# A change to a kernel

A Trainium2 kernel in Tile for eight cores. Each change is traced through the code before it is run; then its result is given, and at the end why.

## The inputs

From the reference program:

~~~python
D_MODEL = 2048
BATCH = 1
SEQ = 256
DEPTH = 2
CHUNK = 64
N_MIXERS = 2
HEAD_DIM = 64
N_HEADS = D_MODEL // HEAD_DIM
N_KV_HEADS = N_HEADS // 8
GROUP = N_HEADS // N_KV_HEADS
WINDOW = 128
WINDOW_CHUNKS = WINDOW // CHUNK
QKV_DIM = (N_HEADS + 2 * N_KV_HEADS) * HEAD_DIM
ROPE_THETA = 10000.0
LRU_WIDTH = D_MODEL
GATE_BLOCKS = 8
GATE_BLOCK_W = LRU_WIDTH // GATE_BLOCKS
CONV_WIDTH = 4
LRU_C = 8.0
D_FF = 4 * D_MODEL
NORM_EPS = 1e-6
NEG_INF = -1e30
kernel_name = "hybrid_swa_sink_rglru_sqrelu_trunk"
_drawn_inputs = setup_float32
def setup_float32(seed: int = 0) -> dict:
    key = jax.random.key(0)
    ks = iter(jax.random.split(key, 32))
    n_a = (DEPTH + N_MIXERS - 1) // N_MIXERS
    n_b = DEPTH // N_MIXERS
    f32 = jnp.float32
    def nrm(shape, fan_in):
        return jax.random.normal(next(ks), shape, f32) * (fan_in ** -0.5)
    def small(shape, s=0.01):
        return jax.random.normal(next(ks), shape, f32) * s
    x = jax.random.normal(next(ks), (BATCH, SEQ, D_MODEL), f32)
    mix_norm = 1.0 + small((DEPTH, D_MODEL), 0.05)
    mlp_norm = 1.0 + small((DEPTH, D_MODEL), 0.05)
    final_norm = 1.0 + small((D_MODEL,), 0.05)
    a_w_qkv = nrm((n_a, D_MODEL, QKV_DIM), D_MODEL)
    a_b_qkv = small((n_a, QKV_DIM))
    a_sinks = jax.random.normal(next(ks), (n_a, N_HEADS), f32) * 0.5
    a_w_o = nrm((n_a, N_HEADS * HEAD_DIM, D_MODEL), N_HEADS * HEAD_DIM)
    a_b_o = small((n_a, D_MODEL))
    b_w_in = nrm((n_b, D_MODEL, 2 * LRU_WIDTH), D_MODEL)
    b_b_in = small((n_b, 2 * LRU_WIDTH))
    b_conv_w = nrm((n_b, CONV_WIDTH, LRU_WIDTH), CONV_WIDTH)
    b_conv_b = small((n_b, LRU_WIDTH))
    b_gate_a_w = nrm((n_b, GATE_BLOCKS, GATE_BLOCK_W, GATE_BLOCK_W), GATE_BLOCK_W)
    b_gate_a_b = small((n_b, LRU_WIDTH))
    b_gate_x_w = nrm((n_b, GATE_BLOCKS, GATE_BLOCK_W, GATE_BLOCK_W), GATE_BLOCK_W)
    b_gate_x_b = small((n_b, LRU_WIDTH))
    u = jax.random.uniform(next(ks), (n_b, LRU_WIDTH), f32, 0.9, 0.999)
    base = u ** (1.0 / LRU_C)
    b_lambda = jnp.log(base) - jnp.log1p(-base)
    b_w_out = nrm((n_b, LRU_WIDTH, D_MODEL), LRU_WIDTH)
    b_b_out = small((n_b, D_MODEL))
    mlp_w_up = nrm((DEPTH, D_MODEL, D_FF), D_MODEL)
    mlp_w_down = nrm((DEPTH, D_FF, D_MODEL), D_FF)
    return {"x": x, "mix_norm": mix_norm, "mlp_norm": mlp_norm, "final_norm": final_norm,
            "a_w_qkv": a_w_qkv, "a_b_qkv": a_b_qkv, "a_sinks": a_sinks, "a_w_o": a_w_o, "a_b_o": a_b_o,
            "b_w_in": b_w_in, "b_b_in": b_b_in, "b_conv_w": b_conv_w, "b_conv_b": b_conv_b,
            "b_gate_a_w": b_gate_a_w, "b_gate_a_b": b_gate_a_b, "b_gate_x_w": b_gate_x_w,
            "b_gate_x_b": b_gate_x_b, "b_lambda": b_lambda, "b_w_out": b_w_out, "b_b_out": b_b_out,
            "mlp_w_up": mlp_w_up, "mlp_w_down": mlp_w_down}
def setup_float32(seed=0):
    import zlib
    import numpy as np
    out = dict(_drawn_inputs(seed))
    spreads = {}
    factors = {'a_b_qkv': 3.539,
     'a_sinks': 8.0,
     'a_b_o': 3.611,
     'b_b_in': 3.978,
     'b_conv_b': 3.937,
     'b_gate_a_b': 64.0,
     'b_gate_x_b': 29.208,
     'b_b_out': 8.0}
    for name, (base, spread) in spreads.items():
        noise = np.random.default_rng([zlib.crc32(name.encode()), seed]).standard_normal(out[name].shape)
        drawn = base * np.exp(spread * noise) if base else spread * noise
        out[name] = __import__('jax').numpy.asarray(drawn.astype(out[name].dtype))
    for name, factor in factors.items():
        out[name] = (out[name] * factor).astype(out[name].dtype)
    return out
def setup_inputs():
    return {k: jnp.asarray(v).astype(jnp.bfloat16) for k, v in setup_float32(0).items()}
~~~

## The kernel

This version passes the check below. Parts that the changes do not touch are left out, as marked.

~~~python
import numpy as np
import ml_dtypes
import concourse.bass as bass
import concourse.tile as tile
from concourse import mybir
BF = mybir.dt.bfloat16
F32 = mybir.dt.float32
ALU = mybir.AluOpType
ACT = mybir.ActivationFunctionType
AX = mybir.AxisListType
D = 2048
KT = D // 128
T = 128
DIMS8 = ("core_a", "core_b", "hbm")
def input_shard_spec():
    return {
        "mlp_norm": (None, DIMS8),
        "a_sinks": (None, DIMS8),
        "a_w_o": (None, None, DIMS8),
        "a_b_o": (None, DIMS8),
        "b_conv_w": (None, None, DIMS8),
        "b_conv_b": (None, DIMS8),
# ... lines 23 to 32 left out
def _rope_tables():
    half = 32
    freqs = 10000.0 ** (-np.arange(half, dtype=np.float32) / half)
    ang = np.arange(256, dtype=np.float32)[:, None] * freqs[None, :].astype(np.float32)
    c, s = np.cos(ang), np.sin(ang)
    return np.concatenate([c, c, -s, s], axis=1).astype(np.float32)
def kernel(tc: tile.TileContext, ins: dict, outs: list) -> None:
    nc = tc.nc
    out = outs[0]
    groups = [list(range(8))]
    pe, dve, act, pool = nc.tensor, nc.vector, nc.scalar, nc.gpsimd
    rope_dram = nc.inline_tensor(_rope_tables(), name="rope_tab")
    ident_dram = nc.inline_tensor(np.eye(128).astype(ml_dtypes.bfloat16), name="ident_bf")
    identf_dram = nc.inline_tensor(np.eye(128).astype(np.float32), name="ident_f")
    bk = np.zeros((2, 256), np.float32)
    bk[0, 0:128] = 1.0
    bk[1, 128:256] = 1.0
    blk_dram = nc.inline_tensor(bk.astype(ml_dtypes.bfloat16), name="blk_ones")
# ... lines 51 to 56 left out
    ):
        pid_sp = nc.sync.partition_id()
        pid_gp = nc.gpsimd.partition_id()
        Ff = [[sb.tile([128, 2048], BF, name=f"F{i}_{t}") for t in range(2)] for i in range(2)]
        Fb = [[Ff[i][t][:, 0:2048].rearrange("p (r f) -> p r f", r=8) for t in range(2)] for i in range(2)]
        ssq_src = [[sb.tile([128, 1], F32, name=f"qs{i}_{t}") for t in range(2)] for i in range(6)]
        ssq_fin = [sb.tile([128, 24], F32, name=f"qf{t}") for t in range(2)]
        ssq_dst = [[sb.tile([128, 8], F32, name=f"qd{i}_{t}") for t in range(2)] for i in range(3)]
        shared = [f[:] for fl in Ff for f in fl] + [q[:] for ql in ssq_dst for q in ql] + [q[:] for q in ssq_fin]
        SYNC = mybir.DependencyInfo(mybir.DependencyClass.Sync, mybir.DependencyReason.DATA)
        chain = []
        pending = []
        def wload(out_ap, in_ap, after=None):
            d = nc.sync.dma_start(out=out_ap, in_=in_ap)
            if len(chain) >= 3:
                tc.add_manual_dep(d.ins, chain[-3].ins.name, SYNC, reason="limits the loads in flight")
            if after is not None:
                tc.add_manual_dep(d.ins, after.ins.name, SYNC, reason="lets the exchange go first")
            chain.append(d)
        def loads(n, after=None):
            for _ in range(min(n, len(pending))):
                pending.pop(0)(after)
                after = None
        xt = [sb.tile([128, D], BF, name=f"x{t}", tag=f"y{t}") for t in range(2)]
        x = ins["x"]
        g0row = sb.tile([16, 128], BF, name="g0row")
        ident = sb.tile([128, 128], BF, name="ident")
        identf = sb.tile([128, 128], F32, name="identf")
        wq = wp.tile([128, KT, 256], BF, name="wq", tag="wA")
        wkv = [wp.tile([128, KT, 64], BF, name=f"wkv{i}") for i in range(2)]
        wqv = ins["a_w_qkv"][0].rearrange("(k p) c -> p k c", p=128)
        bqkv = sb.tile([128, 384], BF, name="bqkv")
        bq = ins["a_b_qkv"]
        rope2 = sb.tile([128, 2, 128], F32, name="rope2")
        rope = [rope2[:, t, :] for t in range(2)]
        sink = sb.tile([128, 4], BF, name="sink")
        NR = 26
        prow = sb.tile([NR, 128], BF, name="prow")
        xs2 = sb.tile([128, 2, 256], BF, name="xs2")
        xs = [xs2[:, t, :] for t in range(2)]
        mask = sb.tile([128, 1024], BF, name="mask")
        pool.memset(mask[:], 0.0)
        pool.memset(mask[0:1, 0:64], 1.0)
        pool.memset(mask[32:33, 64:128], 1.0)
        pool.memset(mask[0:1, 128:640].rearrange("p (h k) -> p h k", h=4)[:, :, 64:128], -1e30)
        m192 = mask[:, 640:1024].rearrange("p (h k) -> p h k", h=2)
        pool.memset(m192[0:1, :, 128:192], -1e30)
        pool.memset(m192[32:33, :, 0:64], -1e30)
        hot = sb.tile([128, 512], BF, name="hot")
        dve.memset(hot[:], 0.0)
        ones_bf = sb.tile([128, 1], BF, name="ones_bf")
        pool.memset(ones_bf[:], 1.0)
        ones_f = sb.tile([128, 128], F32, name="ones_f")
        pool.memset(ones_f[:], 1.0)
        epsb = sb.tile([128, 1], F32, name="epsb")
        pool.memset(epsb[:], 1e-6)
        kz = [sb.tile([128, 2, 128], BF, name=f"kz{t}") for t in range(2)]
        vz = [sb.tile([128, 2, 128], BF, name=f"vz{t}") for t in range(2)]
        vhi = sb.tile([64, 2, 128], BF, name="vhi")
# ... lines 116 to 121 left out
        def kv_load(i):
            nc.sync.dma_start(out=wkv[i][:], in_=wqv[:, :, bass.ds((pid_sp // 2) * 64 + 2048 + 256 * i, 64)])
# ... lines 124 to 133 left out
        wo = wp.tile([128, KT, 256], BF, name="wo", tag="wo")
        def col_loads(w, view):
            for i in range(2):
                pending.append(lambda a, i=i: wload(w[:, 8 * i:8 * i + 8, :], view[:, 8 * i:8 * i + 8, :], a))
        col_loads(wo, ins["a_w_o"][0].rearrange("(k p) c -> p k c", p=128))
        def prow_load(r, ap, n=2):
            pool.dma_start(out=prow[r:r + n, :], in_=ap)
        def rows(ap):
            return ap.rearrange("(j p) -> j p", p=128)
        pool.dma_start(out=xs2[:], in_=x[0, :, bass.ds(pid_gp * 256, 256)].rearrange("(t p) c -> p t c", p=128))
        prow_load(0, ins["mix_norm"][1, bass.ds(pid_gp * 256, 256)].rearrange("(j p) -> j p", p=128))
        prow_load(2, ins["mlp_norm"].rearrange("l (j p) -> (l j) p", p=128), 4)
        prow_load(6, rows(ins["a_b_o"][0, :]))
        prow_load(8, ins["b_b_in"][0, bass.ds(pid_gp * 256, 256)].rearrange("(j p) -> j p", p=128))
        prow_load(10, ins["b_b_in"][0, bass.ds(pid_gp * 256 + 2048, 256)].rearrange("(j p) -> j p", p=128))
        prow_load(12, ins["b_conv_w"][0].rearrange("w (j p) -> (w j) p", p=128), 8)
        prow_load(20, rows(ins["b_conv_b"][0, :]))
        grow = sb.tile([2, 2, 128], BF, name="grow")
        blk = sb.tile([2, 256], BF, name="blk")
        pool.dma_start(out=grow[:, 0, :], in_=rows(ins["b_gate_a_b"][0, :]))
        pool.dma_start(out=grow[:, 1, :], in_=rows(ins["b_gate_x_b"][0, :]))
        pool.dma_start(out=blk[:], in_=blk_dram[:, :])
        prow_load(22, rows(ins["b_lambda"][0, :]))
        prow_load(24, rows(ins["b_b_out"][0, :]))
        up = [[None] * 8, [None] * 8]
        dn = [[None] * 4, [None] * 4]
        def up_load(l, i, tag):
            v = ins["mlp_w_up"][l].rearrange("(k p) c -> p k c", p=128)
            b, q = i // 4, i % 4
            def go(a):
                pl = sb if tag.startswith("x") else wp
                up[l][i] = pl.tile([128, 4, 512], BF, name=f"up{l}_{i}", tag=tag)
                wload(up[l][i][:], v[:, 4 * q:4 * q + 4, 512 * b:512 * b + 512], a)
            pending.append(go)
        def dn_load(l, c, tag):
            v = ins["mlp_w_down"][l].rearrange("(m p) c -> p m c", p=128)
            def go(a, i):
                if i == 0:
                    dn[l][c] = wp.tile([128, 8, 512], BF, name=f"dn{l}_{c}", tag=tag)
                wload(dn[l][c][:, 4 * i:4 * i + 4, :], v[:, 4 * i:4 * i + 4, 512 * c:512 * c + 512], a)
            for i in range(2):
                pending.append(lambda a, i=i: go(a, i))
# ... lines 176 to 180 left out
        wins = {}
        def win_load(a, i, c):
            if c not in wins:
                wins[c] = wp.tile([128, KT, 256], BF, name=f"win{c}", tag=("wB", "wA")[c])
            wload(wins[c][:, 8 * i:8 * i + 8, :],
                  wiv[:, 8 * i:8 * i + 8, bass.ds(pid_sp * 256 + 2048 * c, 256)], a)
# ... lines 187 to 189 left out
        gaw = wp.tile([128, 2, 256], BF, name="gaw")
        gxw = wp.tile([128, 2, 256], BF, name="gxw")
        pending.append(lambda a: wload(gaw[:], ins["b_gate_a_w"][0, 0].rearrange("(k p) c -> p k c", p=128), a))
        pending.append(lambda a: wload(gxw[:], ins["b_gate_x_w"][0, 0].rearrange("(k p) c -> p k c", p=128), a))
        wout = wp.tile([128, KT, 256], BF, name="wout")
# ... lines 195 to 204 left out
        fgs = sb.tile([128, 256], BF, name="fgs")
        pool.dma_start(out=fgs[:], in_=ins["final_norm"][bass.ds(pid_gp * 256, 256)].unsqueeze(0).broadcast_to([128, 256]))
        pool.dma_start(out=identf[:], in_=identf_dram[:, :])
        g0 = sb.tile([128, 16], F32, name="g0")
        def const_g0():
            pg = psm.tile([128, 16], BF, name="pg", tag="s")
            pe.transpose(pg[:], g0row[:], ident[0:16, 0:16])
            dve.tensor_copy(g0[:], pg[:])
        def mmt(name):
            return pm.tile([128, 512], F32, name=name, tag="m")
        with tc.collective(replica_groups=groups, shared_outs=shared, sems=64) as cc:
            sem_i = [0]
            def send(dst, src, pattern, kind):
                s = cc.sems[sem_i[0]]
                sem_i[0] += 1
                inc = cc.remote_dma_broadcast_einops(dst, src, remote_sem=s, **{kind: pattern})
                cc.wait_inc(s, inc, acquire=[dst])
            last = [None]
            def gather_j(i, t, j, src):
                send(Fb[i][t][:, :, j * 128:(j + 1) * 128], src[:, j * 128:(j + 1) * 128], "R p f -> S p R f", "repeat")
            def gather(dst, src):
                send(dst, src[:], "R p f -> S p R f", "repeat")
            def alltoall(dst, src):
                send(dst, src, "R p S f -> S p R f", "rearrange")
            xgT = [sb.tile([128, KT, T], BF, name=f"xgT{t}", tag=f"xg{t}") for t in range(2)]
            qst = {}
            def qkv_stats(t):
                junk = tp.tile([128, D], BF, name="junk", tag="junk", bufs=1)
                ssq = tp.tile([128, 1], F32, name="ssq0", tag="ssq0")
                act.activation(junk[:], xt[t][:], ACT.Square, accum_out=ssq[:])
                lnv = tp.tile([128, 1], F32, name="lnv", tag="lnv")
                act.activation(lnv[:], ssq[:], ACT.Ln, scale=1.0 / D, bias=epsb[:])
                s1 = tp.tile([128, 1], F32, name="s1", tag="s1", bufs=2)
                act.activation(s1[:], lnv[:], ACT.Exp, scale=-0.5)
                qst[t] = s1
            def qkv_trans(t, b, half=None):
                for s in (range(2) if half is None else (half,)):
                    pt = psm.tile([128, 4, 128], BF, name="pt", tag="s")
                    k0 = b * 8 + s * 4
                    for i in range(4):
                        pe.transpose(pt[:, i, :], xt[t][:, (k0 + i) * 128:(k0 + i + 1) * 128], ident[:])
                    dve.tensor_tensor(xgT[t][:, k0:k0 + 4, :], pt[:],
                                      g0[:, k0:k0 + 4].unsqueeze(2).broadcast_to([128, 4, 128]), ALU.mult)
            def warm(n):
                pw = mmt("warm")
                for i in range(n):
                    pe.matmul(pw[:], hot[:, 0:128], hot[:], start=(i == 0), stop=(i == n - 1))
            def qkv_mm(t, which):
                for n in which:
                    p = mmt("pq")
                    w, wd = (wq, 256) if n == 0 else (wkv[n - 1], 64)
                    for k in range(KT):
                        pe.matmul(p[:, 0:wd], xgT[t][:, k, :], w[:, k, :], start=(k == 0), stop=(k == KT - 1))
                    qst[t, n] = p
            def qkv_half(t, b):
                if b == 0:
                    p = mmt("pq1")
                    for n, (c0, wd) in enumerate(((0, 256), (256, 64), (320, 64))):
                        qst[t, n] = p[:, c0:c0 + wd]
                for k in range(8 * b, 8 * b + 8):
                    for n in (1, 2, 0):
                        pe.matmul(qst[t, n], xgT[t][:, k, :], (wq if n == 0 else wkv[n - 1])[:, k, :],
                                  start=(k == 0 and n == 1), stop=(k == KT - 1 and n == 0))
            def qkv_rope(t, n):
# ... lines 269 to 271 left out
                qk = tp.tile([128, wd], F32, name="qk", tag=f"qk{n}")
                dve.scalar_tensor_tensor(qk[:], qst[t, n][:, 0:wd], s1[:], bqkv[:, c0:c0 + wd], ALU.mult, ALU.add)
                v5 = qk[:].rearrange("p (h two d) -> p h two d", h=nh, two=2)
                ta = tp.tile([128, nh, 64], F32, name="ta", tag=f"ta{n}")
                tb = tp.tile([128, nh, 2, 32], F32, name="tb", tag=f"tb{n}")
# ... lines 277 to 282 left out
                if n == 0:
                    qb = tp.tile([128, 4, 64], BF, name="qb", tag="qb")
                    dve.tensor_tensor(qb[:], ta[:], tbv, ALU.add)
                else:
                    qb = tp.tile([128, 2, 64], BF, name="kb", tag="kb")
# ... lines 288 to 290 left out
            def v_head(t):
                v = tp.tile([128, 64], F32, name="vf", tag="vf")
                dve.scalar_tensor_tensor(v[:], qst[t, 2][:, 0:64], qst[t][:], bqkv[:, 320:384], ALU.mult, ALU.add)
                for i in range(2):
                    act.activation(vz[t][:, i, 64 * i:64 * i + 64], v[:], ACT.Copy)
                    if t == 0:
                        act.activation(vhi[:, i, 64 * i:64 * i + 64], v[64:128, :], ACT.Copy)
            def q_heads(t):
                ptq = psm.tile([128, 2, 128], BF, name="ptq", tag="s")
                qbf = qst[t, 0][:].rearrange("p h d -> p (h d)")
                for i in range(2):
                    pe.transpose(ptq[:, i, :], qbf[:, 128 * i:128 * i + 128], ident[:])
                qT = tp.tile([128, 2, 128], BF, name="qT", tag="qT", bufs=2)
                dve.tensor_copy(qT[:], ptq[:])
                qst[t, "qT"] = qT
            def k_head(t):
                ptk = psm.tile([128, 128], BF, name="ptk", tag="s")
                pe.transpose(ptk[:], qst[t, 1][:].rearrange("p h d -> p (h d)"), ident[:])
                for i in range(2):
                    act.activation(kz[t][64 * i:64 * i + 64, i, :], ptk[64 * i:64 * i + 64, :], ACT.Copy)
            nsink = sb.tile([128, 4], F32, name="nsink")
            def neg_sink():
                dve.tensor_scalar(nsink[:], sink[:], -1.0, None, ALU.mult)
            att = {}
            def attn_scores(t):
                qT = qst[t, "qT"]
                W = 128 if t == 0 else 192
                m4 = tp.tile([128, 4], F32, name="m4", tag="m4")
# ... lines 319 to 331 left out
                nm = tp.tile([128, 4], F32, name="nm", tag="nm")
                dve.scalar_tensor_tensor(nm[:], m4[:], -0.125, nsink[:], ALU.mult, ALU.min)
                sd = tp.tile([128, 4], F32, name="sd", tag="sd")
                dve.tensor_tensor(sd[:], sink[:], nm[:], ALU.add)
                att[t] = (sc, nm, sd, W)
            def attn_exp(t):
                sc, nm, sd, W = att[t]
                es = tp.tile([128, 4], F32, name="es", tag="es")
                P = tp.tile([128, 4, W], F32, name="P", tag="junk", bufs=1)
                sm = tp.tile([128, 4], F32, name="sm", tag="sm")
                for h in range(4):
                    act.activation(P[:, h, :], sc[h], ACT.Exp, scale=0.125, bias=nm[:, h:h + 1], accum_out=sm[:, h:h + 1])
                    if h == 0:
                        act.activation(es[:], sd[:], ACT.Exp)
                Pb = tp.tile([128, 4, W], BF, name="Pb", tag="Pb", bufs=1)
                att[t] = (P, sm, es, Pb, W)
            def attn_norm(t, g):
                P, sm, es, Pb, W = att[t]
                q = slice(2 * g, 2 * g + 2)
                den = tp.tile([128, 2], F32, name="den", tag="den", bufs=2)
                dve.tensor_tensor(den[:], sm[:, q], es[:, q], ALU.add)
                dve.reciprocal(den[:], den[:])
                dve.tensor_tensor(Pb[:, q, :], P[:, q, :], den[:].unsqueeze(2).broadcast_to([128, 2, W]), ALU.mult)
            def attn_tr(t, g):
                Pb, W = att[t][3], att[t][4]
                o = W - 128
                pt = psm.tile([128, 2, 128], BF, name="ptp", tag="s")
                for i in range(2):
                    pe.transpose(pt[:, i, :], Pb[:, 2 * g + i, o:o + 128], ident[:])
                PT1 = tp.tile([128, 2, 128], BF, name="PT1", tag="PT1", bufs=2)
                dve.tensor_copy(PT1[:], pt[:])
                PT0 = None
                if t == 1:
                    PT0 = tp.tile([64, 2, 128], BF, name="PT0", tag="PT0", bufs=2)
                    pt0 = psm.tile([64, 2, 128], BF, name="ptp0", tag="s")
# ... lines 367 to 370 left out
            def attn_pv(t, g):
# ... lines 372 to 378 left out
                if g == 0:
                    att[t, "ao"] = tp.tile([128, 256], BF, name="ao", tag="ao", bufs=2)
# ... lines 381 to 383 left out
            cols = sb.tile([128, NR], F32, name="cols")
            xb = [sb.tile([128, 2, T], F32, name=f"xb{t}", tag=f"xb{t}") for t in range(2)]
            def setup_cols():
                pp = psm.tile([128, NR], BF, name="pp", tag="s")
                pe.transpose(pp[:], prow[:], ident[0:NR, 0:NR])
                dve.tensor_copy(cols[:], pp[:])
            def setup_x(t):
                px = psm.tile([128, 2, T], BF, name="px", tag="s")
                for j in range(2):
                    pe.transpose(px[:, j, :], xs[t][:, j * 128:(j + 1) * 128], ident[:])
                for j in range(2):
                    dve.tensor_scalar(xb[t][:, j, :], px[:, j, :], cols[:, 6 + j:7 + j], None, ALU.add)
                resid_gain((0, t), xb[t], 2)
            h = [[sb.tile([128, 2, T], F32, name=f"h{i}_{t}") for t in range(2)] for i in range(2)]
            fin_sem = {}
            def send_fin(t, dst, src):
                if t not in fin_sem:
                    fin_sem[t] = [cc.sems[sem_i[0]], 0, []]
                    sem_i[0] += 1
                f = fin_sem[t]
                f[1] += cc.remote_dma_broadcast_einops(dst, src, remote_sem=f[0], repeat="R p f -> S p R f")
                f[2].append(dst)
            def gather_small(dst, src):
                send(dst.unsqueeze(2), src[:], "R p f -> S p R f", "repeat")
            sqs = {}
            def square(i, t, j, ht):
                if j == 0:
                    sqs[i, t] = tp.tile([128, 2, T], BF, name="sq", tag="sq", bufs=2)
                act.activation(sqs[i, t][:, j, :], ht, ACT.Square)
            def ssq_send(i, t):
                pq = psm.tile([128, 1], F32, name="pssq", tag="s")
                for j in range(2):
                    pe.matmul(pq[:], sqs[i, t][:, j, :], ones_bf[:], start=(j == 0), stop=(j == 1))
                last[0] = act.activation(ssq_src[i][t][:], pq[:], ACT.Copy)
                gather_small(ssq_dst[i][t][:], ssq_src[i][t])
            def tot_col(ap, name):
                tot = tp.tile([128, 1], F32, name=name, tag=name)
                dve.tensor_reduce(tot[:], ap, AX.X, ALU.add)
                return tot
            def scale_row(i, t, pw, name):
                tot = tot_col(ssq_dst[i][t][:], "tot")
                pb = psm.tile([128, 128], F32, name="pb", tag="s")
                pe.matmul(pb[:], tot[:].broadcast_to([128, 128]), identf[:], start=True, stop=True)
                b = tp.tile([128, 128], F32, name=name, tag=name)
                act.activation(b[:], pb[:], ACT.Ln, scale=1.0 / D, bias=epsb[:])
                act.activation(b[:], b[:], ACT.Exp, scale=pw)
                return b
            def scale_col(ap, pw, name):
                tot = tot_col(ap, "totc")
                b = tp.tile([128, 1], F32, name=name, tag=name)
                act.activation(b[:], tot[:], ACT.Ln, scale=1.0 / D, bias=epsb[:])
                act.activation(b[:], b[:], ACT.Exp, scale=pw)
                return b
            KORD = [2 * r + j for j in range(2) for r in range(8)]
            def feat(i, t):
                return Fb[i][t].rearrange("p r (j f) -> p (r j) f", j=2)
            rgs = {}
            def resid_gain(key, resid, gc):
                rgs[key] = tp.tile([128, 2, T], F32, name="rgain", tag=f"rgain{key[1]}")
                for j in range(2):
                    dve.tensor_scalar(rgs[key][:, j, :], resid[:, j, :], cols[:, gc + j:gc + j + 1], None, ALU.mult)
            def proj(i, t, w, resid, gc):
                hg = tp.tile([128, 256], BF, name="hg", tag="hg", bufs=2)
                sv = feat(0, t)
                for j in range(2):
                    po = psm.tile([128, T], F32, name="pproj", tag="s")
                    for n, k in enumerate(KORD):
                        pe.matmul(po[:], w[:, k, j * 128:(j + 1) * 128], sv[:, k, :], start=(n == 0), stop=(n == KT - 1))
                    last[0] = dve.scalar_tensor_tensor(hg[:, j * 128:(j + 1) * 128], po[:], cols[:, gc + j:gc + j + 1],
                                                       rgs[i, t][:, j, :], ALU.mult, ALU.add)
                    gather_j(1, t, j, hg)
                    dve.tensor_tensor(h[0][t][:, j, :], po[:], resid[:, j, :], ALU.add)
                    square(i, t, j, h[0][t][:, j, :])
            hids = {}
            def upq(l, t, b, q, hook=None, at=8):
                ps = mmt("upx")
                sv = feat(1, t)
                for n, k in enumerate(KORD):
                    if hook is not None and n == at:
                        hook()
                    for m in range(2):
                        c = 256 * q + 128 * m
                        pe.matmul(ps[:, m * 128:(m + 1) * 128], up[l][4 * b + k // 4][:, k % 4, c:c + 128], sv[:, k, :],
                                  start=(n == 0 and m == 0), stop=(n == KT - 1 and m == 1))
                def evac():
                    if (l, t) not in hids:
                        hids[l, t] = sb.tile([128, 8, T], BF, name=f"hid{l}_{t}", tag=f"hid{t}")
                    r = tp.tile([128, 256], F32, name="relu", tag="relu", bufs=2)
                    act.activation(r[:], ps[:, 0:256], ACT.Relu)
                    m0 = 4 * b + 2 * q
                    dve.tensor_tensor(hids[l, t][:, m0:m0 + 2, :], ps[:, 0:256].rearrange("p (m f) -> p m f", m=2),
                                      r[:].rearrange("p (m f) -> p m f", m=2), ALU.mult)
                return evac
            def up_half(l, t, b):
                for q in range(2):
                    upq(l, t, b, q)()
            ys = {}
            def down(t, j, p):
                if (0, t) not in ys:
                    ys[0, t] = sb.tile([128, 8, 256], BF, name=f"y0_{t}", tag=f"y{t}")
                y, hid = ys[0, t], hids[0, t]
                ps = mmt("dn")
                for mh in range(2):
                    for n in range(4):
                        c, i = 2 * p + n // 2, 2 * (n % 2) + j
                        for m in range(4 * mh, 4 * mh + 4):
                            pe.matmul(ps[:, n * 128:(n + 1) * 128], dn[0][c][:, m, i * 128:(i + 1) * 128], hid[:, m, :],
                                      start=(m == 0 and n == 0), stop=(m == 7 and n == 3))
                last[0] = act.activation(y[:, 4 * p:4 * p + 4, j * 128:(j + 1) * 128], ps[:].rearrange("p (s f) -> p s f", s=4), ACT.Copy)
                if p == 1:
                    send(Fb[0][t][:, :, j * 128:(j + 1) * 128], y[:, :, j * 128:(j + 1) * 128], "R p S f -> S p R f", "rearrange")
            CUTS = (((0, 128), (128, 128)), ((0, 128), (128, 96), (224, 32)))
            UNITS = ((0, 64), (64, 64), (128, 96), (224, 32))
            def fin_view(i, t, q):
                c0, n = CUTS[t][q]
                return Ff[i][t][:, 8 * c0:8 * (c0 + n)].rearrange("p (r f) -> p r f", r=8)
            def down_tok(t, u):
                if (1, t) not in ys:
                    ys[1, t] = sb.tile([128, 8, 256], BF, name=f"yt{t}", tag=f"y{t}")
# ... lines 503 to 525 left out
            def down_wide(t, j, p):
                if (1, t) not in ys:
                    ys[1, t] = sb.tile([128, 8, 256], BF, name=f"yt{t}", tag=f"y{t}")
# ... lines 529 to 542 left out
            def reduce_setup(t):
                s2b = scale_row(0, t, -1.0, f"s2b{t}")
                sg = []
                rgs[3, t] = tp.tile([128, 2, T], F32, name="rgain3", tag=f"rgain{t}")
                for j in range(2):
                    sg.append(tp.tile([128, T], F32, name="s2g", tag=f"s2g{j}"))
                    dve.tensor_scalar(sg[j][:], s2b[:], cols[:, j:j + 1], None, ALU.mult)
                    dve.tensor_scalar(rgs[3, t][:, j, :], h[0][t][:, j, :], cols[:, j:j + 1], None, ALU.mult)
                return s2b, sg
            def reduce(t, j, s2b):
                ps = psm.tile([128, T], F32, name="ysum", tag="s")
                for r in range(8):
                    pe.matmul(ps[:], ident[:], Fb[0][t][:, r, j * 128:(j + 1) * 128], start=(r == 0), stop=(r == 7))
                if j == 0:
                    rgs[1, t] = tp.tile([128, 256], BF, name="hg2", tag="hg", bufs=2)
                hg = rgs[1, t]
                tm = tp.tile([128, T], F32, name="tm", tag="tm", bufs=2)
                dve.tensor_tensor(tm[:], ps[:], s2b[1][j][:], ALU.mult)
                last[0] = dve.tensor_tensor(hg[:, j * 128:(j + 1) * 128], tm[:], rgs[3, t][:, j, :], ALU.add)
                gather_j(1, t, j, hg)
                dve.tensor_tensor(tm[:], ps[:], s2b[0][:], ALU.mult)
                dve.tensor_tensor(h[1][t][:, j, :], tm[:], h[0][t][:, j, :], ALU.add)
                square(1, t, j, h[1][t][:, j, :])
            def add_bout(t):
                for j in range(2):
                    dve.tensor_scalar(h[1][t][:, j, :], h[1][t][:, j, :], cols[:, 24 + j:25 + j], None, ALU.add)
                resid_gain((2, t), h[1][t], 4)
            htok = {}
            def htok_stage(t):
                pt = psm.tile([128, 2, 128], F32, name="pht", tag="s")
                for j in range(2):
                    pe.transpose(pt[:, j, :], h[0][t][:, j, :], identf[:])
                htok[t] = sb.tile([128, 2, 128], F32, name=f"htok{t}", tag=f"xb{t}")
                act.activation(htok[t][:], pt[:], ACT.Copy)
            def fin_sum(t, q, s2):
                c0, n = CUTS[t][q]
                ps = psm.tile([128, 192], F32, name="ysum", tag="s")
# ... lines 580 to 582 left out
                hn = tp.tile([128, 192], F32, name="hn", tag="hn", bufs=2)
                dve.scalar_tensor_tensor(hn[:, 0:n], ps[:, 0:n], s2[:], htok[t][:].rearrange("p a b -> p (a b)")[:, c0:c0 + n], ALU.mult, ALU.add)
                hb = tp.tile([128, n], BF, name="hb", tag=f"hb{q}", bufs=2)
                dve.tensor_tensor(hb[:], hn[:, 0:n], fgs[:, c0:c0 + n], ALU.mult)
                send_fin(t, Fb[1][t][:, :, c0:c0 + n], hb[:])
                sq = tp.tile([128, 192], F32, name="sqf", tag="sqf")
                act.activation(sq[:, 0:n], hn[:, 0:n], ACT.Square, accum_out=ssq_src[3 + q][t][:])
                send_fin(t, ssq_fin[t][:, 8 * q:8 * q + 8].unsqueeze(2), ssq_src[3 + q][t][:])
            def fin_out(t):
                cc.wait_inc(fin_sem[t][0], fin_sem[t][1], acquire=fin_sem[t][2])
                sc = scale_col(ssq_fin[t][:, 0:8 * len(CUTS[t])], -0.5, "scf")
                ot = sb.tile([128, 8, 256], BF, name=f"ot{t}", tag=f"xg{t}")
                for b in range(4):
                    dst = ot[:, 2 * b:2 * b + 2, :]
                    dve.tensor_scalar(dst, Fb[1][t][:, 2 * b:2 * b + 2, :], sc[:], None, ALU.mult)
                    (nc.sync if b % 2 == 0 else act).dma_start(
                        out=out[0, t * 128:(t + 1) * 128, b * 512:(b + 1) * 512], in_=dst.rearrange("p r f -> p (r f)"))
            xc_in = [sb.tile([128, 3 + 256], F32, name=f"xc{j}") for j in range(2)]
            hs = [sb.tile([128, 256], F32, name=f"hs{j}") for j in range(2)]
            clam = sb.tile([128, 2], F32, name="clam")
            cbx = sb.tile([128, 2], F32, name="cbx")
            zero = sb.tile([128, 4], F32, name="zero")
            pool.memset(zero[:], 0.0)
            def rg_setup():
                for j in range(2):
                    dve.tensor_scalar(xc_in[j][:, 0:3], zero[:, 0:3], cols[:, 10 + j:11 + j], None, ALU.subtract)
                sw = tp.tile([128, 2], F32, name="sw", tag="sw")
# ... lines 610 to 615 left out
                nl = tp.tile([128, 2], F32, name="nl", tag="nl")
                dve.tensor_scalar(nl[:], lam, -1.0, None, ALU.mult)
                ab = tp.tile([128, 2], F32, name="ab", tag="ab")
                dve.tensor_tensor(ab[:], lam, nl[:], ALU.min)
                e = tp.tile([128, 2], F32, name="el", tag="el")
                act.activation(e[:], ab[:], ACT.Exp)
                l1 = tp.tile([128, 2], F32, name="l1", tag="l1")
                act.activation(l1[:], e[:], ACT.Ln, bias=1.0)
                mxl = tp.tile([128, 2], F32, name="mxl", tag="mxl")
                dve.tensor_scalar(mxl[:], nl[:], 0.0, None, ALU.max)
                sp = tp.tile([128, 2], F32, name="sp", tag="sp")
                dve.tensor_tensor(sp[:], mxl[:], l1[:], ALU.add)
                dve.tensor_scalar(clam[:], sp[:], -8.0, None, ALU.mult)
            rg = {}
            def win_mm(t, c, hook=None, at=8):
                win = wins[c // 2]
                c = c % 2
                sv = feat(1, t)
                ps = mmt("win")
                for n, k in enumerate(KORD):
                    if hook is not None and n == at:
                        hook()
                    pe.matmul(ps[:, 0:128], win[:, k, c * 128:(c + 1) * 128], sv[:, k, :], start=(n == 0), stop=(n == KT - 1))
                return ps[:, 0:128]
            def rg_x(t):
                o = 3 + t * T
                xc = tp.tile([128, 2, T], F32, name="xcv", tag="xcv")
                xcb = tp.tile([128, 2, T], BF, name="xcb", tag="xcb", bufs=2)
                got = []
                def srow():
                    got.append(scale_row(1, t, -0.5, f"sb{t}"))
                def conv(j, w):
                    if w == 0:
                        dve.tensor_scalar(xc[:, j, :], xc_in[j][:, o - 3:o - 3 + T], cols[:, 12 + j:13 + j], cbx[:, j:j + 1], ALU.mult, ALU.add)
                        return
                    dst = xc if w < 3 else xcb
                    dve.scalar_tensor_tensor(dst[:, j, :], xc_in[j][:, o - 3 + w:o - 3 + w + T], cols[:, 12 + 2 * w + j:13 + 2 * w + j],
                                             xc[:, j, :], ALU.mult, ALU.add)
                ps = win_mm(t, 2)
                srow()
                dve.tensor_tensor(xc_in[0][:, o:o + T], ps, got[0][:], ALU.mult)
                ps = win_mm(t, 3)
                conv(0, 0)
                dve.tensor_tensor(xc_in[1][:, o:o + T], ps, got[0][:], ALU.mult)
                for w in range(4):
                    if w > 0:
                        conv(0, w)
                    conv(1, w)
                rg[t] = (got[0], xc, xcb)
            def rg_y(t):
                sbr, xc, xcb = rg[t]
                yb = tp.tile([128, 2, T], F32, name="yb", tag="yb", bufs=2)
                z = []
                def gates():
                    pgs = [mmt("gates") for _ in range(2)]
                    for g in range(2):
                        pe.matmul(pgs[g][:, 0:256], grow[:, g, :], blk[:], start=True, stop=False)
                    for k in range(2):
                        for g, w in enumerate((gaw, gxw)):
                            for e in range(2):
                                pe.matmul(pgs[g][:, e * 128:(e + 1) * 128], w[:, k, e * 128:(e + 1) * 128], xcb[:, k, :],
                                          start=False, stop=(e == 1 and k == 1))
                    for g in range(2):
                        z.append(tp.tile([128, 2, T], F32, name=f"sg{g}", tag=f"sg{g}"))
                        dve.tensor_scalar(z[g][:], pgs[g][:, 0:256].rearrange("p (e f) -> p e f", e=2), -80.0, None, ALU.max)
                for j in range(2):
                    ps = win_mm(t, j, gates if j == 1 else None, 15)
                    dve.tensor_tensor(yb[:, j, :], ps, sbr[:], ALU.mult)
                    dve.tensor_scalar(yb[:, j, :], yb[:, j, :], cols[:, 8 + j:9 + j], None, ALU.add)
                yc = tp.tile([128, 2, T], F32, name="yc", tag="yc")
                dve.tensor_scalar(yc[:], yb[:], -10.0, 10.0, ALU.max, ALU.min)
                y2 = tp.tile([128, 2, T], F32, name="y2", tag="y2")
                dve.tensor_tensor(y2[:], yc[:], yc[:], ALU.mult)
                dve.scalar_tensor_tensor(y2[:], y2[:], 1.0 / 0.044715, yc[:], ALU.add, ALU.mult)
                rg[t] = (xcb, yb, y2, z)
            rst = {}
            def rg_mid(t, relu):
                xc, yb, e, z = rg[t]
                mu = tp.tile([128, 2, T], F32, name="mu", tag="mu")
                a = tp.tile([128, 2, T], F32, name="av", tag="av")
                u = tp.tile([128, 2, T], F32, name="u", tag="u")
                act.activation(z[0][:], z[0][:], ACT.Exp, scale=-1.0)
                act.activation(z[0][:], z[0][:], ACT.Ln, bias=1.0)
                act.activation(z[0][:], z[0][:], ACT.Exp, scale=-1.0)
                for j in range(2):
                    act.activation(a[:, j, :], z[0][:, j, :], ACT.Exp, scale=clam[:, j:j + 1])
                dve.scalar_tensor_tensor(mu[:], a[:], -1.0, a[:], ALU.mult, ALU.mult)
                dve.tensor_scalar(mu[:], mu[:], 1.0, 1e-18, ALU.add, ALU.max)
                act.activation(e[:], e[:], ACT.Exp, scale=-1.5957691216057308 * 0.044715)
                relu()
                act.activation(z[1][:], z[1][:], ACT.Exp, scale=-1.0)
                act.activation(z[1][:], z[1][:], ACT.Ln, bias=1.0)
                act.activation(mu[:], mu[:], ACT.Ln)
                dve.scalar_tensor_tensor(u[:], mu[:], 0.5, z[1][:], ALU.mult, ALU.subtract)
                act.activation(e[:], e[:], ACT.Ln, bias=1.0)
                act.activation(u[:], u[:], ACT.Exp)
                dve.tensor_tensor(u[:], u[:], xc[:], ALU.mult)
                act.activation(e[:], e[:], ACT.Exp, scale=-1.0)
                rst[t] = (a, u, e)
            def rg_c(t):
                a, u, e = rst[t]
                yb = rg[t][1]
                ho = tp.tile([128, 256], BF, name="ho", tag="ao", bufs=2)
                init = [0.0 if t == 0 else hs[j][:, T - 1:T] for j in range(2)]
                for j in range(2):
                    dve.tensor_tensor_scan(hs[j][:, t * T:(t + 1) * T], a[:, j, :], u[:, j, :], init[j], ALU.mult, ALU.add)
                    if j == 0:
                        dve.tensor_tensor(yb[:], yb[:], e[:], ALU.mult)
                    last[0] = dve.tensor_tensor(ho[:, j * T:(j + 1) * T], hs[j][:, t * T:(t + 1) * T], yb[:, j, :], ALU.mult)
                    gather_j(0, t, j, ho)
            ET = mybir.EngineType
            with tc.manual_schedule(engines={ET.PE, ET.Pool, ET.DVE, ET.Activation, ET.SP}):
# ... lines 728 to 797 left out
                down(0, 0, 1)
                loads(1, last[0])
                down(0, 1, 1)
                reduce(0, 0, s20)
                loads(1, last[0])
                e0 = upq(0, 1, 0, 1, lambda: reduce(0, 1, s20), 13)
                e0()
                upq(0, 1, 1, 0, lambda: ssq_send(1, 0), 13)()
                loads(10, last[0])
# ... lines 807 to 812 left out
                rg_c(0)
                loads(1, last[0])
                down(1, 0, 1)
                s21 = reduce_setup(1)
                add_bout(0)
                proj(2, 0, wout, h[1][0], 4)
                loads(1, last[0])
                down(1, 1, 1)
                loads(1, last[0])
                ssq_send(2, 0)
                upq(1, 0, 0, 0, lambda: reduce(1, 0, s21), 8)()
                loads(1, last[0])
                upq(1, 0, 0, 1, lambda: reduce(1, 1, s21), 6)()
                upq(1, 0, 1, 0, lambda: ssq_send(1, 1), 6)()
                loads(16, last[0])
                rg_x(1)
                rg_y(1)
# ... lines 830 to 858 left out
~~~

## The check

Each version is built for the chip and then run in the instruction-level simulator with its race detector on. The run must end, and the outputs must be finite and agree with the reference within bounds. A version can fail by a data race, a semaphore race, a deadlock, NaN or inf, wrong values, a read of memory that it has not written, or a refusal by the build. The simulator fills memory that was never written with NaN and refuses most reads of bytes that still belong to an earlier tile. Tile gives a tile its slot at its first write; tiles of one tag take their slots in the order in which the code first writes them, while other ready work may be reordered; a deadlock over slots is found when the kernel is built.

## Change 1, to the kernel above

~~~diff
--- before.py
+++ after.py
@@ -9,6 +9,7 @@
 ACT = mybir.ActivationFunctionType
 AX = mybir.AxisListType
 D = 2048
+RD = D ** -0.5
 KT = D // 128
 T = 128
 DIMS8 = ("core_a", "core_b", "hbm")
@@ -44,10 +45,6 @@
     rope_dram = nc.inline_tensor(_rope_tables(), name="rope_tab")
     ident_dram = nc.inline_tensor(np.eye(128).astype(ml_dtypes.bfloat16), name="ident_bf")
     identf_dram = nc.inline_tensor(np.eye(128).astype(np.float32), name="ident_f")
-    bk = np.zeros((2, 256), np.float32)
-    bk[0, 0:128] = 1.0
-    bk[1, 128:256] = 1.0
-    blk_dram = nc.inline_tensor(bk.astype(ml_dtypes.bfloat16), name="blk_ones")
     with (
         tc.sbuf_pool(name="wp", bufs=1) as wp,
         tc.sbuf_pool(name="sb", bufs=1) as sb,
@@ -90,7 +87,7 @@
         rope2 = sb.tile([128, 2, 128], F32, name="rope2")
         rope = [rope2[:, t, :] for t in range(2)]
         sink = sb.tile([128, 4], BF, name="sink")
-        NR = 26
+        NR = 30
         prow = sb.tile([NR, 128], BF, name="prow")
         xs2 = sb.tile([128, 2, 256], BF, name="xs2")
         xs = [xs2[:, t, :] for t in range(2)]
@@ -148,11 +145,8 @@
         prow_load(10, ins["b_b_in"][0, bass.ds(pid_gp * 256 + 2048, 256)].rearrange("(j p) -> j p", p=128))
         prow_load(12, ins["b_conv_w"][0].rearrange("w (j p) -> (w j) p", p=128), 8)
         prow_load(20, rows(ins["b_conv_b"][0, :]))
-        grow = sb.tile([2, 2, 128], BF, name="grow")
-        blk = sb.tile([2, 256], BF, name="blk")
-        pool.dma_start(out=grow[:, 0, :], in_=rows(ins["b_gate_a_b"][0, :]))
-        pool.dma_start(out=grow[:, 1, :], in_=rows(ins["b_gate_x_b"][0, :]))
-        pool.dma_start(out=blk[:], in_=blk_dram[:, :])
+        prow_load(26, rows(ins["b_gate_a_b"][0, :]))
+        prow_load(28, rows(ins["b_gate_x_b"][0, :]))
         prow_load(22, rows(ins["b_lambda"][0, :]))
         prow_load(24, rows(ins["b_b_out"][0, :]))
         up = [[None] * 8, [None] * 8]
@@ -414,7 +408,7 @@
                 pq = psm.tile([128, 1], F32, name="pssq", tag="s")
                 for j in range(2):
                     pe.matmul(pq[:], sqs[i, t][:, j, :], ones_bf[:], start=(j == 0), stop=(j == 1))
-                last[0] = act.activation(ssq_src[i][t][:], pq[:], ACT.Copy)
+                last[0] = act.activation(ssq_src[i][t][:], pq[:], ACT.Copy, scale=1.0 / D)
                 gather_small(ssq_dst[i][t][:], ssq_src[i][t])
             def tot_col(ap, name):
                 tot = tp.tile([128, 1], F32, name=name, tag=name)
@@ -422,17 +416,21 @@
                 return tot
             def scale_row(i, t, pw, name):
                 tot = tot_col(ssq_dst[i][t][:], "tot")
+                b = tp.tile([128, 128], F32, name=name, tag=name)
                 pb = psm.tile([128, 128], F32, name="pb", tag="s")
+                if pw == -1.0:
+                    dve.tensor_scalar(tot[:], tot[:], 1e-6, None, ALU.add)
+                    dve.reciprocal(tot[:], tot[:])
+                else:
+                    act.activation(tot[:], tot[:], ACT.Ln, bias=epsb[:])
+                    act.activation(tot[:], tot[:], ACT.Exp, scale=pw)
                 pe.matmul(pb[:], tot[:].broadcast_to([128, 128]), identf[:], start=True, stop=True)
-                b = tp.tile([128, 128], F32, name=name, tag=name)
-                act.activation(b[:], pb[:], ACT.Ln, scale=1.0 / D, bias=epsb[:])
-                act.activation(b[:], b[:], ACT.Exp, scale=pw)
+                act.activation(b[:], pb[:], ACT.Copy)
                 return b
             def scale_col(ap, pw, name):
                 tot = tot_col(ap, "totc")
                 b = tp.tile([128, 1], F32, name=name, tag=name)
-                act.activation(b[:], tot[:], ACT.Ln, scale=1.0 / D, bias=epsb[:])
-                act.activation(b[:], b[:], ACT.Exp, scale=pw)
+                pool.tensor_scalar(b[:], tot[:], 1e-6, pw, ALU.add, ALU.pow)
                 return b
             KORD = [2 * r + j for j in range(2) for r in range(8)]
             def feat(i, t):
@@ -586,7 +584,7 @@
                 dve.tensor_tensor(hb[:], hn[:, 0:n], fgs[:, c0:c0 + n], ALU.mult)
                 send_fin(t, Fb[1][t][:, :, c0:c0 + n], hb[:])
                 sq = tp.tile([128, 192], F32, name="sqf", tag="sqf")
-                act.activation(sq[:, 0:n], hn[:, 0:n], ACT.Square, accum_out=ssq_src[3 + q][t][:])
+                act.activation(sq[:, 0:n], hn[:, 0:n], ACT.Square, scale=RD, accum_out=ssq_src[3 + q][t][:])
                 send_fin(t, ssq_fin[t][:, 8 * q:8 * q + 8].unsqueeze(2), ssq_src[3 + q][t][:])
             def fin_out(t):
                 cc.wait_inc(fin_sem[t][0], fin_sem[t][1], acquire=fin_sem[t][2])
@@ -668,47 +666,53 @@
                 z = []
                 def gates():
                     pgs = [mmt("gates") for _ in range(2)]
-                    for g in range(2):
-                        pe.matmul(pgs[g][:, 0:256], grow[:, g, :], blk[:], start=True, stop=False)
                     for k in range(2):
                         for g, w in enumerate((gaw, gxw)):
                             for e in range(2):
                                 pe.matmul(pgs[g][:, e * 128:(e + 1) * 128], w[:, k, e * 128:(e + 1) * 128], xcb[:, k, :],
-                                          start=False, stop=(e == 1 and k == 1))
+                                          start=(k == 0 and e == 0), stop=(e == 1 and k == 1))
                     for g in range(2):
                         z.append(tp.tile([128, 2, T], F32, name=f"sg{g}", tag=f"sg{g}"))
-                        dve.tensor_scalar(z[g][:], pgs[g][:, 0:256].rearrange("p (e f) -> p e f", e=2), -80.0, None, ALU.max)
-                for j in range(2):
-                    ps = win_mm(t, j, gates if j == 1 else None, 15)
-                    dve.tensor_tensor(yb[:, j, :], ps, sbr[:], ALU.mult)
-                    dve.tensor_scalar(yb[:, j, :], yb[:, j, :], cols[:, 8 + j:9 + j], None, ALU.add)
-                yc = tp.tile([128, 2, T], F32, name="yc", tag="yc")
-                dve.tensor_scalar(yc[:], yb[:], -10.0, 10.0, ALU.max, ALU.min)
-                y2 = tp.tile([128, 2, T], F32, name="y2", tag="y2")
-                dve.tensor_tensor(y2[:], yc[:], yc[:], ALU.mult)
-                dve.scalar_tensor_tensor(y2[:], y2[:], 1.0 / 0.044715, yc[:], ALU.add, ALU.mult)
-                rg[t] = (xcb, yb, y2, z)
+                        for e in range(2):
+                            dve.tensor_scalar(z[g][:, e, :], pgs[g][:, e * 128:(e + 1) * 128], cols[:, 26 + 2 * g + e:27 + 2 * g + e], -80.0, ALU.add, ALU.max)
+                ps = mmt("winy")
+                sv = feat(1, t)
+                for half in range(2):
+                    for j in range(2):
+                        for k in range(8 * half, 8 * half + 8):
+                            if half == 1 and j == 1 and k == 15:
+                                gates()
+                            pe.matmul(ps[:, j * 128:(j + 1) * 128], wins[0][:, k, j * 128:(j + 1) * 128], sv[:, k, :],
+                                      start=(half == 0 and j == 0 and k == 0), stop=(k == 15 and j == 1))
+                dve.tensor_tensor(yb[:], ps[:, 0:256].rearrange("p (j f) -> p j f", j=2), sbr[:].unsqueeze(1).broadcast_to([128, 2, T]), ALU.mult)
+                rg[t] = (xcb, yb, z)
             rst = {}
             def rg_mid(t, relu):
-                xc, yb, e, z = rg[t]
+                xc, yb, z = rg[t]
                 mu = tp.tile([128, 2, T], F32, name="mu", tag="mu")
                 a = tp.tile([128, 2, T], F32, name="av", tag="av")
                 u = tp.tile([128, 2, T], F32, name="u", tag="u")
+                yc = tp.tile([128, 2, T], F32, name="yc", tag="yc")
+                e = tp.tile([128, 2, T], F32, name="y2", tag="y2")
                 act.activation(z[0][:], z[0][:], ACT.Exp, scale=-1.0)
                 act.activation(z[0][:], z[0][:], ACT.Ln, bias=1.0)
                 act.activation(z[0][:], z[0][:], ACT.Exp, scale=-1.0)
                 for j in range(2):
+                    dve.tensor_scalar(yb[:, j, :], yb[:, j, :], cols[:, 8 + j:9 + j], None, ALU.add)
                     act.activation(a[:, j, :], z[0][:, j, :], ACT.Exp, scale=clam[:, j:j + 1])
+                dve.tensor_scalar(yc[:], yb[:], -10.0, 10.0, ALU.max, ALU.min)
+                dve.tensor_tensor(e[:], yc[:], yc[:], ALU.mult)
                 dve.scalar_tensor_tensor(mu[:], a[:], -1.0, a[:], ALU.mult, ALU.mult)
+                dve.scalar_tensor_tensor(e[:], e[:], 1.0 / 0.044715, yc[:], ALU.add, ALU.mult)
                 dve.tensor_scalar(mu[:], mu[:], 1.0, 1e-18, ALU.add, ALU.max)
-                act.activation(e[:], e[:], ACT.Exp, scale=-1.5957691216057308 * 0.044715)
                 relu()
                 act.activation(z[1][:], z[1][:], ACT.Exp, scale=-1.0)
+                act.activation(mu[:], mu[:], ACT.Ln)
                 act.activation(z[1][:], z[1][:], ACT.Ln, bias=1.0)
-                act.activation(mu[:], mu[:], ACT.Ln)
                 dve.scalar_tensor_tensor(u[:], mu[:], 0.5, z[1][:], ALU.mult, ALU.subtract)
+                act.activation(e[:], e[:], ACT.Exp, scale=-1.5957691216057308 * 0.044715)
+                act.activation(u[:], u[:], ACT.Exp)
                 act.activation(e[:], e[:], ACT.Ln, bias=1.0)
-                act.activation(u[:], u[:], ACT.Exp)
                 dve.tensor_tensor(u[:], u[:], xc[:], ALU.mult)
                 act.activation(e[:], e[:], ACT.Exp, scale=-1.0)
                 rst[t] = (a, u, e)
@@ -803,7 +807,7 @@
                 e0 = upq(0, 1, 0, 1, lambda: reduce(0, 1, s20), 13)
                 e0()
                 upq(0, 1, 1, 0, lambda: ssq_send(1, 0), 13)()
-                loads(10, last[0])
+                loads(8, last[0])
                 rg_x(0)
                 rg_y(0)
                 e0 = upq(0, 1, 1, 1)
@@ -816,7 +820,7 @@
                 s21 = reduce_setup(1)
                 add_bout(0)
                 proj(2, 0, wout, h[1][0], 4)
-                loads(1, last[0])
+                loads(2, last[0])
                 down(1, 1, 1)
                 loads(1, last[0])
                 ssq_send(2, 0)
~~~

### Trace

1. The diff, hunk by hunk.
 - `RD = D ** -0.5` is added.
 - `bk` and `blk_dram` go.
 - `NR` goes from 26 to 30, which widens `prow`, `pp` and `cols`.
 - `grow`, `blk` and their three loads go; `prow` rows 26 to 29 take the gate biases.
 - `ssq_send` scales by 1/D while copying PSUM to `ssq_src`.
 - `scale_row` does its arithmetic on `tot` [128,1] before the matmul into `pb` (tag "s"); `scale_col` becomes one Pool instruction.
 - The final Square takes `scale=RD`.
 - `gates` loses the bias matmul; `rg_y` sums both halves in one "winy" tile (tag "m"); the polynomial moves to `rg_mid`; `rg[t]` has three members.
 - `loads(10)` becomes 8 and a later `loads(1)` becomes 2.

2. Are rows 26 to 29 written before they are read? `prow_load(26, ...)` writes rows 26 and 27 and `prow_load(28, ...)` rows 28 and 29, each from a [2,128] view of the sort `grow[:, 0, :]` took. The ranges 0-1, 2-5, 6-11, 12-19, 20-25 and 26-29 cover all 30 rows. `pe.transpose(pp[:], prow[:], ident[0:NR, 0:NR])` yields [128,30], whose bf16 run is of even length, so the Trainium skill's PSUM rule on paired 2-byte transpose words is met. Every row has its writer.

3. Do the bias columns match? `26 + 2 * g + e` gives 26 and 27 for g=0, 28 and 29 for g=1. The removed matmul put row e of `grow` on columns e*128 to e*128+127, so partition p received bias e*128+p. `cols[p, 26+2g+e]` is that value, and `ALU.add` then max with -80 keeps the earlier sum and clamp. The operands are one PSUM tensor, one fp32 pointer scalar and an immediate.

4. With the opening bias matmul gone, does each gate column start clean? For g=0, k=0, e=0 has `start=True`, writing columns 0-127; e=1 has no start. On the PSUM page of the Trainium skill, a first matmul clears the bits of its whole bank over the quadrants written, so e=1 overwrites and k=1 adds. The g=1 group has another tile and hence another bank. The last matmul is k=1, e=1, with stop.

5. Does "winy" survive the same test? Trip half=0, j=0, k=0 starts and clears. Half=0, j=1, k=0 finds clear bits in columns 128-255 and overwrites. In half=1, k=8 to 15 adds for j=0, then for j=1; just before j=1, k=15, `gates()` writes two other tiles, whose starts cannot clear this bank. The final matmul stops. Each j gets 16 distinct k. `feat` maps k to 2r+j and `wins[0][:, k, ...]` uses the same k, so leaving `KORD` changes only the order of addition. Earlier code also held three "m" tiles here: the j=1 window and two gates. PE issues the gates and then one more window matmul; DVE evacuates gates first and "winy" second, so neither queue waits on a later item of its own. No cycle.

6. Can PE stall on a gather that arrives too late? `rg_x` already reads all 16 slices of `feat(1, t)` before `rg_y`, so k=1 waits for nothing new.

7. Does the three-member `rg[t]` break a reader? `rg_y` unpacks what `rg_x` stored, `rg_mid` unpacks `xc, yb, z`, and `rg_c` takes `rg[t][1]`, still `yb`. In `rg_mid` `e` is written first by the DVE square, then by the polynomial step, and only later by ACT's Exp. DVE order is bias adds, `yc`, `e`, `mu`, `e`, `mu`, `u`; ACT needs `mu` at its Ln, `e` afterwards, and `u` after z[1]'s Ln. Each DVE result needed is issued before the ACT instruction that uses it and depends only on earlier ACT work. At |yc|=10 the exponent is about 1223.6*0.07135 = 87.3, below the fp32 limit near 88.7. Finite.

8. Is 1/D applied exactly once everywhere? `ssq_send` feeds `ssq_dst[0..2]`; `scale_row` and `scale_col` now omit 1/D. The fin sums go through Square with D**-0.5, which squares to 1/D. `qkv_stats` keeps its own scale with its own `ssq`. Eight partial means add up to the mean. Once each.

9. Does `scale_row` hold the same value? tot[k] becomes 1/(mean+1e-6) for -1.0, or exp(-0.5*ln(mean+eps)). The stationary operand tot[k] broadcast over m, against the fp32 identity, gives out[m,n]=tot[n], as before. DVE or ACT writes in place before PE reads, all on a tracked tile.

10. Is the Pool instruction legal? `tot` and `b` are SBUF, so the rule that GpSimd cannot reach PSUM is not touched. Per partition, a core reads and writes its own lanes. The base is mean+1e-6, positive, and pw is negative. Whether Pool takes `ALU.pow` the Trainium skill does not say; no printed line refuses it. Could its wait on `tot` block sends queued behind it? The data awaited come from sends placed earlier in the same program on every core, so none depends on a later one.

11. Do fewer loads starve a reader? The cumulative count is 2 lower after the first change and 1 lower from the second until `loads(16)`. Readers in between include those of `wins`, `gaw`, `gxw`, `wout` and `up[1][0..7]`. The order of `pending` and the earlier calls lie partly in lines left out, so the slack cannot be formed. Starting a load later reuses a slot no sooner, so it adds no overwriting.

12. Weighing: the scaling, bank clearing, indices and engine order all close. The riskiest new access is the "winy" accumulation around the gates' starts, closed by `start=(half == 0 and j == 0 and k == 0)` in a bank of its own. What remains open is pow on Pool and the load slack, neither shown to fail by a printed line. The forecast is a pass.

Verdict before the run: it passes the check (chance of passing: 82 in 100).

### Result

The version was refused by the build.

~~~text
AssertionError: tensor_scalar on nc.gpsimd: op0=add and op1=pow must each be one of bypass, add, subtract, mult, max, min, is_equal, is_gt, is_ge, is_le, is_lt, the Pool engine's TENSOR_SCALAR op set (neuron-cc: NCC_IXCG966 "Instruction engine check failed (Pool)"; a bit-vector op pair is a Vector-engine-only form there, NCC_IBIR766). not_equal and the bit-vector ops run on nc.vector.tensor_scalar; divide, pow, mod and abs_max on neither engine's tensor_scalar
~~~

## Trying a fix

The build refuses a `tensor_scalar` on `nc.gpsimd` with op0=add and op1=pow. Change 1 brings it in with `pool.tensor_scalar(b[:], tot[:], 1e-6, pw, ALU.add, ALU.pow)` in `scale_col`; `add` is in the listed Pool set and `pow` is not. Step 10 asked whether Pool takes the operation and left it open. The message also says that `pow` runs on neither engine's `tensor_scalar`, so a move to `dve` would be refused too. The repair must supply (mean + 1e-6) ** pw for any `pw`, without a second 1/D, since the sources now carry it. `Ln` with `bias=epsb[:]`, then `Exp` with `scale=pw`, does that, as `scale_row` already does for exponents other than -1.0. No other printed line uses `ALU.pow`.

~~~diff
--- before.py
+++ after.py
@@ -431,5 +431,6 @@
                 tot = tot_col(ap, "totc")
                 b = tp.tile([128, 1], F32, name=name, tag=name)
-                pool.tensor_scalar(b[:], tot[:], 1e-6, pw, ALU.add, ALU.pow)
+                act.activation(b[:], tot[:], ACT.Ln, bias=epsb[:])
+                act.activation(b[:], b[:], ACT.Exp, scale=pw)
                 return b
             KORD = [2 * r + j for j in range(2) for r in range(8)]
~~~

The refused instruction is gone, and the two activations stand where the passing kernel had them, with the same tiles and no new slot; only the 1/D factor differs, which the senders now apply. The remaining risk is a second fault that the build refusal hid, above all the cumulative load count, lower by two before left-out lines that may read `wout` or a window weight. The index, scaling and PSUM arguments still hold, so a pass is likelier. Chance of passing: 83 in 100.

The patched version passed the check.

The run confirms that the `Ln` and `Exp` pair is accepted and that the whole change, with the reduced load counts, passes; the patched version was not run on a chip. The patch cures the fault: the power is the intended one, and 1/D is applied once. It gives up the move of `scale_col` from ACT to Pool. The load counts and the other hunks were not tested alone, so none is proven by itself.

## Why change 1 failed

The rule comes from the message: each of the two ops of a Pool `tensor_scalar` must be in that engine's listed set. The assertion falls when the call is made, whatever the value of `pw`. Before the change, `scale_col` formed the power with two ACT activations, so no ALU op of Pool was in question.

On a chip. The build refuses this version, so no program exists and nothing reaches a chip.

The trace in hindsight. Step 10 went wrong. It had no list of the ops that Pool's `tensor_scalar` takes, and it went on from the fact that "no printed line refuses it". Memory, lanes and sign were checked; the op was not, and step 12 still forecast a pass.

The printed code gave a warning: no other printed line uses `ALU.pow`. In the same diff `scale_row` computes its powers with `dve.reciprocal` for -1.0 and with `ACT.Ln` and `ACT.Exp` otherwise, and the replaced `scale_col` lines used Ln and Exp as well. A new op on a new engine, with no printed precedent, was the riskiest operand of the change. Step 12 listed it as open but named "winy" as the riskiest access.

Step 11 is not a slip: before `loads(16)` the change of 8 for 10 and 2 for 1 leaves the count 2 lower, then 1 lower, as stated, and the step says why the slack cannot be formed. The patched version keeps these load counts and passes.

To carry over. When a change moves arithmetic to another engine with an ALU op that no printed line uses there, check that op against that engine's instruction form; on Pool's `tensor_scalar` the message admits no `pow`, and it says the Vector engine's form takes none either.
